# A change to a kernel

A Trainium2 kernel in raw Bass. Each change is traced through the code before it is run; then its result is given, and at the end why.

## The inputs

From the reference program:

~~~python
D_MODEL = 1024
BATCH = 1
SEQ = 256
DEPTH = 4
N_MIXERS = 3
N_A = (DEPTH + 2) // 3
N_B = (DEPTH + 1) // 3
N_C = DEPTH // 3
N_HEADS = 16
HEAD_DIM = D_MODEL // N_HEADS
D_FF = ((8 * D_MODEL // 3 + 127) // 128) * 128
ROPE_THETA = 500000.0
ROT_DIM = HEAD_DIM // 4
Q_BLOCK = 128
EPS = 1e-6
NEG = -1e30
MOBA_BLOCK = 256
MOBA_TOPK = 3
MOBA_Q_CHUNK = 32
MLA_Q_RANK = 384
MLA_KV_RANK = 256
MLA_NOPE = 64
MLA_ROPE = 32
MLA_V = 64
MLA_IN = MLA_Q_RANK + MLA_KV_RANK + MLA_ROPE
DEPTH_2 = 2
H_A = 4
DH_A = 64
W_A = H_A * 2 * DH_A
ROPE_THETA_2 = 10000.0
H_B = 8
N_B_2 = 64
W_B = H_B * N_B_2
R_W = 64
R_A = 64
R_G = 160
RWKV_LN_EPS = 64e-5
H_C = 4
DK_C = 128
DV_C = 128
W_C = H_C * DK_C
HGRN_CHUNK = 32
D_FF_2 = 2816
N_MOD = 9
P_A = 3 * W_A
P_B = 3 * W_B + R_W + R_A + R_G
P_C = 4 * W_C
P_G = 3 * D_MODEL
P_TOTAL = P_A + P_B + P_C + P_G
_drawn_inputs = setup_inputs
def setup_inputs(seed=0):
    out = dict(first_inputs(seed))
    for name, value in second_inputs(seed + 1).items():
        if name != "x":
            out[name + "_2"] = value
    return out
def setup_inputs(seed=0):
    import zlib
    import numpy as np
    out = dict(_drawn_inputs(seed))
    spreads = {}
    factors = {'norm_ffn1': 3.247,
     'norm_ffn2': 3.848,
     'mla_q_norm': 8.0,
     'mla_kv_norm': 8.0,
     'final_norm': 2.759,
     'norm_w_2': 6.021,
     'qk_norm_w_2': 22.105,
     'lambda_qk_2': 5.908,
     'subln_w_2': 200.0,
     'rwkv_w2_2': 4.087,
     'rwkv_a0_2': 8.0,
     'rwkv_k_k_2': 200.0,
     'rwkv_k_a_2': 4.399,
     'rwkv_ln_w_2': 200.0,
     'rwkv_ln_b_2': 200.0,
     'hgrn_lower_bounds_2': 8.0,
     'hgrn_norm_w_2': 37.126}
    for name, (base, spread) in spreads.items():
        noise = np.random.default_rng([zlib.crc32(name.encode()), seed]).standard_normal(out[name].shape)
        drawn = base * np.exp(spread * noise) if base else spread * noise
        out[name] = __import__('jax').numpy.asarray(drawn.astype(out[name].dtype))
    for name, factor in factors.items():
        out[name] = (out[name] * factor).astype(out[name].dtype)
    return out
~~~

## The kernel

This version passes the check below. Parts that the changes do not touch are left out, as marked.

~~~python
import math
from contextlib import ExitStack
import numpy as np
import concourse.bass as bass
from concourse import mybir
F32 = mybir.dt.float32
F32R = mybir.dt.float32r
I32 = mybir.dt.int32
ALU = mybir.AluOpType
ACT = mybir.ActivationFunctionType
AX = mybir.AxisListType
P = 128
D = 1024
KC = D // P
SEQ = 256
# ... lines 16 to 35 left out
H_B, N_B = 8, 64
# ... lines 37 to 44 left out
BC = W_B // P
BLK = 64
LEVELS = [1, 2, 4, 8, 16, 32, 64]
# ... lines 48 to 62 left out
class Step:
    def __init__(self, s, j=None):
        self.s, self.j = s, j
    def n(self, per=1, add=0):
        fixed = per * self.s + add
        return fixed if self.j is None else fixed + self.j * (2 * per)
    def half(self, per, add=0):
        fixed = per * (self.s // 2) + add
        return fixed if self.j is None else fixed + self.j * per
# ... lines 72 to 83 left out
    def at(self, layer, name, k=0):
        return self.sem, layer * len(self.order) + self.first[name] + k
    def next(self, name):
        assert self.order[self.raised % len(self.order)] == name, (name, self.raised)
        self.raised += 1
        return self.sem, 1
class Counts:
# ... lines 91 to 103 left out
        self.sb = 0
# ... lines 105 to 114 left out
        self.rows = 0
        self.entries = 0
        self.split = 0
    def dmas(self, w, per):
        first = self.first + (self.first + w.s) % 2
        fixed = DMA * (self.landed[w.odd] + per * ((w.s - first) // 2 + 1))
        return fixed if w.j is None else fixed + w.j * (DMA * per)
# ... lines 122 to 134 left out
def program(nc, A, out):
    ctx = ExitStack()
    with ctx:
        def sb(name, shape, dt=F32):
            return ctx.enter_context(nc.sbuf_tensor(name, shape, dt))
        def sem(name):
            return ctx.enter_context(nc.semaphore(name))
        bank = [ctx.enter_context(nc.psum_tensor(f"bank{i}", [P, 512], F32)) for i in range(8)]
        proj_ps = bank[0:2]
        turn_ps = bank[2]
        down_ps = bank[3:7]
# ... lines 146 to 196 left out
        def view(*shape):
            size = int(np.prod(shape))
            at, place[0] = place[0], place[0] + size
            assert place[0] <= ARENA, place[0]
            flat = arena[:, at:at + size]
            names = "abcd"[:len(shape)]
            return flat if len(shape) == 1 else flat.rearrange(
                f"p ({' '.join(names)}) -> p {' '.join(names)}", **dict(zip(names, shape)))
# ... lines 205 to 207 left out
        ident = sb("ident", [P, P])
# ... lines 209 to 263 left out
            return x_hi_parts[c // BC][:, c % BC, :]
        pair_x_hi_parts = [wproj_hi[i][:, PAIR_COLS:KC * 512].rearrange("p (c s) -> p c s", s=SEQ) for i in range(2)]
        def pair_x_hi(c):
            return pair_x_hi_parts[c // BC][:, c % BC, :]
        def pair_half(half):
# ... lines 269 to 275 stand in the diff
                    modrow[:].rearrange("p a n -> p (a n)")[:, 0:2 * D].rearrange("p (c n) -> p c n", c=KC)]
        mod_acc = [mod_zone[:, 2 * D + b * 256:2 * D + (b + 1) * 256] for b in range(3 * W_B // 256)]
        mod_acc += [modrow[:].rearrange("p a n -> p (a n)")[:, 2 * D + b * 256:2 * D + (b + 1) * 256]
                    for b in range(MOD_TILES - len(mod_acc))]
        prod_mask = sb("prod_mask", [P, 2, 2, P])
# ... lines 281 to 293 left out
        rw_r, rw_k, rw_v_, rw_a = (view(BC, SEQ) for _ in range(4))
        rw_kk, rw_p, rw_t0, rw_t1, rw_t2 = (view(BC, SEQ) for _ in range(5))
# ... lines 296 to 306 left out
        inverses = [view(2, 4, BLK) for _ in range(4)]
        diag, part = ([view(4, BLK) for _ in range(4)] for _ in range(2))
# ... lines 309 to 311 left out
        y_sb = [view(4, BLK) for _ in range(4)]
# ... lines 313 to 316 left out
            return mats_first[:, 4 * u:4 * u + 4, kind] if u < 2 else late_mats[u - 2][:, :, kind]
        rows_of = [slice(0, BLK), slice(BLK, P)]
        solve_ps = (aux_ps, down_ps[1])
        place[0] = 0
# ... lines 321 to 327 stand in the diff
        mla_c = view(NT, MLA_IN)
        q_raw = modrow[:, 0, :]
        f_raw = lora_w[:, 0:2, :].rearrange("p a n -> p (a n)")
        g_raw = oT[1][:].rearrange("p c s -> p (c s)")
# ... lines 332 to 336 left out
        f_in = [[sem(f"ffn_in{odd}_{half}") for half in range(2)] for odd in range(2)]
        cols_hi, cols_lo = sem("cols_hi"), sem("cols_lo")
        pair_in = [[sem(f"pair_in{odd}_{half}") for half in range(2)] for odd in range(2)]
# ... lines 340 to 375 left out
        tiles = range(NT)
        LV = len(LEVELS) - 2
# ... lines 378 to 389 left out
        n_lv = len(LEVELS) + 1
        hg_abs, hg_ln = Events(sem("hgrn_abs"), ("abs", 1)), Events(sem("hgrn_ln"), ("ln", 1))
        hb_abs, hb_ln = Events(sem("hgrn_abs_lb"), ("abs", 1)), Events(sem("hgrn_ln_lb"), ("ln", 1))
        hg_ex = Events(sem("hgrn_exp"), ("ex", n_lv))
        hg_x = Events(sem("hgrn_x"), ("x", n_lv))
        hg_upd = Events(sem("hgrn_upd"), ("upd", n_lv))
        hg_acc = Events(sem("hgrn_acc"), ("acc", n_lv + 1))
        hg_s = Events(sem("hgrn_s"), ("s", n_lv + 1))
        hg_o = Events(sem("hgrn_o"), ("o", n_lv + 1))
# ... lines 399 to 405 left out
        hy_in = [[sem(f"hybrid_in{which}_{half}") for half in range(2)] for which in range(3)]
# ... lines 407 to 431 left out
        def _(pool):
            nc.gpsimd.memset(ident[:, :], 0.0)
            nc.gpsimd.memset(vec_row[:], 0.0)
            pool.drain()
            nc.gpsimd.affine_select(out=ident[:, :], in_=ident[:, :], compare_op=ALU.not_equal, fill=1.0,
                                    base=0, pattern=[[-1, P]], channel_multiplier=1).then_inc(ident_ready, 1)
            nc.gpsimd.memset(causal[:], 0.0)
            nc.gpsimd.memset(causal_rev[:], 0.0)
            nc.gpsimd.memset(pastneg[:], 0.0)
# ... lines 441 to 447 stand in the diff
                                    compare_op=ALU.is_ge, fill=0.0, base=0, pattern=[[-1, 2], [0, 64]],
                                    channel_multiplier=0)
            nc.gpsimd.affine_select(out=headsum[:].rearrange("p (a b) -> p a b", a=2)[64:128],
                                    in_=headsum[:].rearrange("p (a b) -> p a b", a=2)[64:128],
# ... lines 452 to 454 left out
            nc.gpsimd.affine_select(out=restart[:].rearrange("p (a b) -> p a b", b=BLK),
                                    in_=restart[:].rearrange("p (a b) -> p a b", b=BLK), compare_op=ALU.is_gt,
                                    fill=0.0, base=0, pattern=[[0, SEQ // BLK], [1, BLK]], channel_multiplier=0)
            for kb in range(2):
                for kind in range(2):
# ... lines 460 to 466 stand in the diff
                half = both[:, :, 1, :]
                nc.gpsimd.affine_select(out=half, in_=half, compare_op=ALU.is_ge, fill=0.0, base=0,
                                        pattern=[[-2 * m, nb], [0, m]], channel_multiplier=1)
                pool.drain()
                nc.gpsimd.affine_select(out=half, in_=half, compare_op=ALU.is_ge, fill=0.0, base=m - 1,
# ... lines 472 to 478 stand in the diff
            nc.gpsimd.affine_select(out=causal[:], in_=causal[:], compare_op=ALU.is_ge, fill=NEG,
                                    base=0, pattern=[[P, NT], [-1, SEQ]], channel_multiplier=1)
            nc.gpsimd.affine_select(out=causal_rev[:], in_=causal_rev[:], compare_op=ALU.is_ge, fill=NEG,
                                    base=P, pattern=[[-P, NT], [-1, SEQ]], channel_multiplier=1)
# ... lines 483 to 510 left out
            def mod_part(i):
                first, last = i * MOD_TILES, (i + 1) * MOD_TILES
                pool.wait_ge(ff_act, 2 * FF_STEPS * i + 4)
                for k in range(first, last):
                    tile = mod_tile[k % 2]
                    pool.wait_ge(mod_in[k % 2], DMA * (k // 2 + 1))
                    nc.gpsimd.tensor_tensor(tile, tile, cond[:, :].unsqueeze(2).broadcast_to([P, KC, 256]), ALU.mult)
# ... lines 518 to 554 left out
            for l in range(DEPTH_2):
# ... lines 556 to 564 left out
                for s in range(4 * LV):
# ... lines 566 to 570 left out
                    nc.gpsimd.tensor_tensor(part[u], diag[u],
                                            lvl_blocks[:, i + 1, :].unsqueeze(1).broadcast_to([P, 4, BLK]),
# ... lines 573 to 579 left out
        def _(sp):
# ... lines 581 to 584 left out
            def ffn(gate, up, down, lead, after=None, small=None, pairs=None):
                def columns(f, w, d, gate=gate, up=up, dst=None, behind_ffn=True):
                    if dst is None:
# ... lines 588 to 593 left out
                    for half in range(2):
                        rows = slice(half * BC, (half + 1) * BC)
                        for k, src in enumerate((gate, up)):
# ... lines 597 to 607 left out
                def load(f, w, d):
                    columns(f.plus(1), w.plus(1), d.plus(1), behind_ffn=f.j is not None or f.s > 0 or not lead)
                    rows(f, d)
                    if small is not None and f.j is None and f.s == 0:
# ... lines 612 to 614 left out
                if after is not None:
                    columns(Step(0), Step(n.load + FF_STEPS), Step(n.ffn + FF_STEPS), *after)
                if pairs is not None:
# ... lines 618 to 630 left out
            def heads_in_halves(w_qkv, i, w):
# ... lines 632 to 634 left out
                for half in range(2):
                    chunks = slice(half * BC, (half + 1) * BC)
# ... lines 637 to 666 left out
            def gate_block(l, b, w, lo):
# ... lines 668 to 670 left out
                elif b == 2:
                    sp.wait_ge(proj_done, 2 * (st.s - 2) + 2)
                elif b == 4:
                    sp.wait_ge(*hg_o.at(l, "o", n_lv - 1))
# ... lines 675 to 680 left out
                for half in range(2):
                    chunks = slice(half * kc // 2, (half + 1) * kc // 2)
# ... lines 683 to 689 left out
            def small_loads():
# ... lines 691 to 711 left out
                sp.dma_start(grow[:, :], A["final_norm"].rearrange("(a d) -> a d", a=1).broadcast_to([P, D])).then_inc(const_in, DMA)
                sp.dma_start(freq[:, :], A["rope_freq"].rearrange("(a d) -> a d", a=1).broadcast_to([P, NROPE])).then_inc(const_in, DMA)
                sp.dma_start(qkw[:].rearrange("p a b c -> p (a b c)"), A["qk_norm_w_2"].rearrange("a b c -> (a b c)").unsqueeze(0)
                              .broadcast_to([P, DEPTH_2 * 2 * DH_A])).then_inc(const_in, DMA)
                sp.dma_start(lqk[:].rearrange("p a b c -> p (a b c)"), A["lambda_qk_2"].rearrange("a b c -> (a b c)").unsqueeze(0)
                              .broadcast_to([P, DEPTH_2 * 4 * DH_A])).then_inc(const_in, DMA)
            for l in range(DEPTH):
# ... lines 719 to 724 left out
                elif l % 3 == 1:
# ... lines 726 to 733 left out
            for l in range(DEPTH_2):
# ... lines 735 to 740 left out
                for i, name in enumerate(("w_out_a_2", "w_out_b_2", "w_out_c_2")):
# ... lines 742 to 748 left out
        def _(pe):
# ... lines 750 to 805 left out
            def ffn(scaled, then=None, rows={}, besides=None, sums=MOD_COLS):
                def gate_up(st, w, t, mid=None, entering=False):
# ... lines 808 to 810 left out
                    toks = slice(t * P, (t + 1) * P)
# ... lines 812 to 850 left out
                def down(st, first, final, rows=range(NT), chunks=range(2), besides=None):
                    pe.wait_ge(act_split, st.n(1, 1))
                    pe.wait_ge(rows_lo, st.n(1, 1))
                    for t in rows:
                        for c in chunks:
                            for h in range(2):
                                if besides is not None and (c, h) != (chunks[0], 0):
                                    besides()
                                toks = slice((c * NT + t) * P, (c * NT + t + 1) * P)
# ... lines 860 to 924 left out
            def attend(kind, mid=None):
# ... lines 926 to 936 left out
                def rounded_pass(k, t, of_x, of_w):
                    w = load_at(k)
                    toks = slice(t * P, (t + 1) * P)
# ... lines 940 to 943 left out
                    for c in range(KC):
# ... lines 945 to 953 left out
                        last = nc.tensor.matmul(proj_ps[t][:, 0:384], rounded(x), rounded(part[:, c, :]),
                                                start=opens and c == 0, stop=closes and c == KC - 1,
                                                skip_group_check=True)
# ... lines 957 to 1008 left out
                def scores(k):
# ... lines 1010 to 1013 left out
                    def product(hd, t):
                        m = qkT[0:dk, hd] if heads_cat else qkT[DH * hd:DH * (hd + 1), 0]
                        cols, keys = ((slice(SEQ, SEQ + P), P), (slice(0, SEQ), SEQ))[t]
# ... lines 1017 to 1291 left out
            def project_f(blocks, banks=proj_ps, free=False):
                for block in blocks:
                    for half in range(2):
                        project_half(block, half, banks, free)
                    n.loaded(1, 2)
                    n.lin += 1
            def mod_sums(ps, columns=range(MOD_COLS), signal=True):
# ... lines 1299 to 1306 left out
                elif signal and ps is aux_ps:
                    last.then_inc(mod_begun, 1)
            def mod_row(l, k, half):
# ... lines 1310 to 1312 left out
                for c in range(BC):
                    at = (3 * k + 2) * KC + BC * half + c
                    last = nc.tensor.matmul(aux_ps[:, c * P:(c + 1) * P], modcol[:, l, at:at + 1].broadcast_to([P, P]),
                                            ident[:, :], start=True, stop=True)
# ... lines 1317 to 1324 left out
            def rwkv(l):
# ... lines 1326 to 1332 left out
                def lora(c):
                    return slice((c % 2) * SEQ, (c % 2 + 1) * SEQ), slice(c * P, (c + 1) * P), (turn_ps, aux_ps)[c // 2]
                for c in range(BC):
                    dst, cols, g_ps = lora(c)
                    nc.tensor.matmul(down_ps[c // 2][:, dst], lora_w[0:64, 0, cols], rw_xwa[0:64], start=True,
                                     stop=True)
                    nc.tensor.matmul(down_ps[2 + c // 2][:, dst], lora_w[64:128, 0, cols], rw_xwa[64:128],
                                     start=True, stop=True)
                turned()
                for c in range(BC):
                    dst, cols, g_ps = lora(c)
                    nc.tensor.matmul(g_ps[:, dst], lora_w[:, 1, cols], rw_xg1[:], start=(c % 2 == 0), stop=False,
                                     skip_group_check=True)
                for c in range(BC):
                    dst, cols, g_ps = lora(c)
                    last = nc.tensor.matmul(g_ps[:, dst], lora_w[0:32, 2, cols], rw_xg2[0:32], start=False,
                                            stop=(c % 2 == 1), skip_group_check=True)
                last.then_inc(*rw_pe.next("lora"))
                def head_sums(banks):
                    for half in range(2):
                        last = nc.tensor.matmul(banks[half][:, :], headsum[:, :],
# ... lines 1354 to 1356 left out
                def from_state(ps, c, which, start):
                    return nc.tensor.matmul(ps[:, c * P:(c + 1) * P], kr_in[:, c, which, :], state[:, c, :],
                                            start=start and c == 0, stop=not start, skip_group_check=True)
                def of_heads(ps, t, kind, by, start, stop, heads=range(8)):
                    for q in heads:
                        cols = slice(q * N_B, (q + 1) * N_B)
                        last = nc.tensor.matmul(ps[:, cols], mats(t, q)[:, kind], by[:, cols], start=start and q == 0, stop=stop,
                                                skip_group_check=True)
                    return last
                def block_times(t, blk):
                    name, rows = ("first", "u")[blk], rows_of[blk]
                    for g in range(2):
                        if blk:
                            pe.wait_ge(*rw_v.at(l, f"step{t}", g))
                        for q in range(4 * g, 4 * g + 4):
                            cols = slice(q * N_B, (q + 1) * N_B)
                            at = slice((4 * blk + q % 4) * N_B, (4 * blk + q % 4 + 1) * N_B)
# ... lines 1374 to 1376 left out
                def first_moved(t):
                    for g in range(2):
                        pe.wait_ge(*rw_v.at(l, f"neg{t}", g))
                        for q in range(4 * g, 4 * g + 4):
                            cols = slice(q * N_B, (q + 1) * N_B)
                            at = slice(q % 4 * N_B, (q % 4 + 1) * N_B)
                            last = nc.tensor.matmul(solve_ps[g][BLK:P, at], mats(t, q)[0:BLK, 2, BLK:P], u_neg[0:BLK, cols],
                                                    start=True, stop=True)
                        last.then_inc(*rw_pe.next(f"moved{t}"))
                def state_part(which, by):
                    for c in range(BC):
                        cols = slice(c * P, (c + 1) * P)
                        last = nc.tensor.matmul(down_ps[0][:, cols], kb_tok[:, which, cols], by[:, cols],
                                                start=which == 0 and c == 0, stop=which == 1, skip_group_check=True)
# ... lines 1391 to 1400 left out
                for t in range(NT):
                    for c in range(BC):
                        last = nc.tensor.transpose(down_ps[t][:, c * P:(c + 1) * P], rw_v_[:, c, t * P:(t + 1) * P],
                                                   ident[:, :])
# ... lines 1405 to 1413 left out
                for c in range(BC):
                    nc.tensor.transpose(down_ps[2][:, c * P:(c + 1) * P], k_end[:, c, :], ident[:, :])
                    last = nc.tensor.transpose(down_ps[3][:, c * P:(c + 1) * P], b_end[:, c, :], ident[:, :])
                last.then_inc(*rw_pe.next("kb_turn"))
                pe.wait_ge(*rw_act.at(l, "kb_c"))
                for k in range(0, 16, 2):
# ... lines 1420 to 1423 left out
                    for a, sources in enumerate(((kh, k1), (bh, b1))):
                        for blk, src in enumerate(sources):
                            lo = t * P + blk * BLK
                            for odd, rows in enumerate(rows_of):
                                ps = down_ps[(q + odd) % 4][:, :].rearrange("p (a b n) -> p a b n", a=2, b=2)
                                last = nc.tensor.matmul(ps[:, a, :, blk * BLK:(blk + 1) * BLK],
                                                        src[rows, c, t * P:(t + 1) * P],
                                                        kr_all[rows, c, :, lo:lo + BLK], start=True, stop=True)
# ... lines 1432 to 1437 left out
                for u in range(4):
# ... lines 1439 to 1443 left out
                    for q in range(4):
                        for rows in rows_of:
                            last = nc.tensor.matmul(y_ps[u][rows, q * BLK:(q + 1) * BLK], inverses[u][rows, 0, q, :],
                                                    ident_blocks[rows, :], start=True, stop=True)
                    last.then_inc(*rw_pe.next("x0"))
                def product_with_inverse(s):
# ... lines 1450 to 1455 left out
                    for q in range(4):
                        for rows in rows_of:
                            last = nc.tensor.matmul(y_ps[u][rows, q * BLK:(q + 1) * BLK], part[u][rows, q, :],
                                                    inverses[u][rows, 1, q, :], start=True, stop=True)
                    last.then_inc(*rw_y.next("y"))
                def corrections(s):
                    i, u = divmod(s, 4)
                    pe.wait_ge(*rw_act.at(l, "yc", s))
                    for q in range(4):
                        for rows in rows_of:
                            last = nc.tensor.matmul(down_ps[u][rows, q * BLK:(q + 1) * BLK], y_sb[u][rows, q, :],
                                                    inverses[u][rows, 0, q, :], start=True, stop=True)
                    if i < LV - 1:
                        for q in range(4):
                            for rows in rows_of:
                                last = nc.tensor.matmul(down_ps[u][rows, (4 + q) * BLK:(5 + q) * BLK],
# ... lines 1472 to 1508 left out
            def first_gate_rows(l, t, ps, chunks=range(KC)):
                which, count = hybrid_landed(l, 0)
                rhs = wproj[Step(n.load).odd][:, :].rearrange("p (c n) -> p c n", c=KC)
                for c in chunks:
                    if t == 0 and c % (KC // 2) == 0:
                        pe.wait_ge(hy_in[which][c // (KC // 2)], count)
                    last = nc.tensor.matmul(ps[:, :], xT[:, c, t * P:(t + 1) * P], rhs[:, c, :],
                                            start=(c == 0), stop=(c == KC - 1), skip_group_check=True)
                if chunks[-1] == KC - 1:
                    last.then_inc(proj_done, 1)
            def split_linear(l, b, x, w_x, kc, mid=None):
# ... lines 1520 to 1523 left out
                def products(t, of_x, of_w, start, stop):
                    for c in range(kc):
                        if t == 0 and c % (kc // 2) == 0:
# ... lines 1527 to 1529 left out
                            elif of_w == "lo":
                                pe.wait_ge(hy_lo, split_count(l, b) + 1 + half)
                        if t == 0 and w_x[of_x] is not None and (of_x, of_w) != ("hi", "lo") and c % (kc // len(w_x[of_x])) == 0:
                            pe.wait_ge(*w_x[of_x][c // (kc // len(w_x[of_x]))])
                        last = nc.tensor.matmul(proj_ps[t][:, :], rounded(x_of[of_x][:, c, t * P:(t + 1) * P]),
                                                rounded(w_of[of_w][:, c, :]), start=start and c == 0,
                                                stop=stop and c == kc - 1, skip_group_check=True)
# ... lines 1537 to 1544 left out
                if mid is not None:
                    mid()
                products(1, "lo", "hi", False, True).then_inc(proj_done, 1)
                n.loaded(1, 0)
                n.lin += 1
            def hgrn(l):
                def values(i):
# ... lines 1552 to 1568 stand in the diff
                n.lin += 1
                pe.wait_ge(*rw_v.at(l, "ln"))
# ... lines 1571 to 1599 stand in the diff
            def hybrid(l):
                attend_diff(l, lambda: turn_x(1, True))
                rwkv(l)
                hgrn(l)
# ... lines 1604 to 1620 left out
            def turn_vectors():
                pe.wait_ge(masks_ready, 1)
                pe.wait_ge(rest_in, REST_DMAS * DMA)
                for i, rows in list(enumerate(VEC_ROWS))[1:]:
                    last = nc.tensor.transpose(aux_ps[:, (i - 1) * P:(i - 1) * P + rows], vec_row[0:rows, i, :],
                                               ident[0:rows, 0:rows])
# ... lines 1627 to 1629 left out
            nc.tensor.transpose(turn_ps[:, 0:VEC_1_ROWS], vec_row[0:VEC_1_ROWS, 0, :],
                                ident[0:VEC_1_ROWS, 0:VEC_1_ROWS]).then_inc(vec_turned, 1)
# ... lines 1632 to 1650 left out
        def _(act):
            n = Counts()
            def square(t, final=False):
                if n.hidden == 0:
                    act.wait_ge(x_in, DMA)
                elif final:
# ... lines 1657 to 1661 left out
            def round_x(t, gain, parts=x_hi_parts):
                scale, bias = gain
                toks = slice(t * P, (t + 1) * P)
                for h in range(2):
                    n.turned += 1
                    act.wait_ge(x_turned, n.turned)
                    if bias is not None and h == 1:
                        n.full += 1
                        act.wait_ge(x_full, n.full)
                    for c in range(BC):
                        k = BC * h + c
                        dst, src = rounded(parts[h][:, c, toks]), down_ps[2 * t + h][:, c * P:(c + 1) * P]
                        if bias is None:
# ... lines 1675 to 1679 left out
            def round_columns(f, w, src=None, parts=range(2)):
                src = wproj[w.odd] if src is None else src
                for half in parts:
                    act.wait_ge(f_in[f.odd][half], f.half(2 * DMA, 2 * DMA))
                    cols = slice(half * BC * 512, (half + 1) * BC * 512)
# ... lines 1685 to 1693 left out
            def copy_odd(kc, gain=None, bias=None, dst=xT):
                for g in range(1, (kc + 1) // 2, 2):
                    act.wait_ge(tr_odd, n.odd + 1)
                    for c in range(2 * g, min(2 * g + 2, kc)):
                        src = aux_ps[:, (c - 2 * g) * SEQ:(c - 2 * g + 1) * SEQ]
                        if gain is None:
                            last = nc.scalar.copy(dst[:, c, :], src)
                        elif bias is None:
# ... lines 1702 to 1754 left out
            def evacuate(i, w, t, dst, width, scale=None):
# ... lines 1756 to 1758 left out
                if scale is None:
# ... lines 1760 to 1768 left out
            def attend(kind):
# ... lines 1770 to 1808 left out
                def weights(k, hd):
# ... lines 1810 to 1813 left out
                    for t, cols in ((1, slice(0, SEQ)), (0, slice(SEQ, SEQ + P))):
# ... lines 1815 to 1833 left out
                for k in range(pairs):
# ... lines 1835 to 1845 left out
                    elif kind == "moba":
# ... lines 1847 to 1965 left out
            def keep(dst, banks, halves):
                for half in halves:
                    act.wait_ge(proj_done, 2 * n.load + 1 + half)
                    nc.scalar.copy(dst[:, half * 512:(half + 1) * 512], banks[half][:, :]).then_inc(ln_ev, 1)
# ... lines 1970 to 1972 left out
            def rwkv(l):
# ... lines 1974 to 2034 left out
                for u in range(4):
                    act.wait_ge(*rw_pe.at(l, "x0", u))
                    nc.scalar.copy(inverses[u][:, 1].rearrange("p q n -> p (q n)"),
                                   y_ps[u][:, 0:4 * BLK]).then_inc(*rw_act.next("x0c"))
                for s in range(4 * LV):
                    act.wait_ge(*rw_y.at(l, "y", s))
                    nc.scalar.copy(y_sb[s % 4].rearrange("p q n -> p (q n)"),
                                   y_ps[s % 4][:, 0:4 * BLK]).then_inc(*rw_act.next("yc"))
# ... lines 2043 to 2058 left out
            def hgrn(l):
# ... lines 2060 to 2064 left out
                nc.scalar.activation(h_t, h_t, ACT.Ln, bias=1.0).then_inc(*hg_ln.next("ln"))
# ... lines 2066 to 2069 left out
                if l > 0:
# ... lines 2071 to 2073 left out
                    nc.scalar.activation(h_t, h_t, ACT.Ln, bias=1.0).then_inc(*hb_ln.next("ln"))
# ... lines 2075 to 2099 left out
                act.wait_ge(*hg_o.at(l, "o", n_lv))
# ... lines 2101 to 2209 left out
        def _(v):
# ... lines 2211 to 2229 left out
            def take_x(t, gain, hi_parts=None, rest=True):
                scale, bias = gain
                toks = slice(t * P, (t + 1) * P)
# ... lines 2233 to 2264 left out
            def rest_of_x(t, hi_parts=x_hi_parts):
                toks = slice(t * P, (t + 1) * P)
                v.drain()
                for h in range(2):
                    n.rounded += 1
                    v.wait_ge(x_rounded, 4 * n.rounded)
                    V.tensor_tensor(rounded(x_lo[:, BC * h:BC * (h + 1), toks]), xT[:, BC * h:BC * (h + 1), toks],
                                    hi_parts[h][:, :, toks], ALU.subtract).then_inc(x_split, 1)
# ... lines 2273 to 2387 left out
            def attend(kind):
# ... lines 2389 to 2393 left out
                def prepare(k):
# ... lines 2395 to 2403 left out
                    else:
# ... lines 2405 to 2408 left out
                        keys = buf[:, :, 192:448].rearrange("p t (m d) -> p t m d", d=P)
# ... lines 2410 to 2619 left out
            def mla(then):
# ... lines 2621 to 2630 left out
                kr = mla_c[:, :, MLA_IN - MLA_ROPE:MLA_IN].unsqueeze(2)
                half = MLA_ROPE // 2
                y = kr_sb[:, :, :].unsqueeze(2)
# ... lines 2634 to 2666 left out
            def decays(l):
                V.memset(hs, 0.0)
                v.wait_ge(*hg_ln.at(l, "ln"))
                V.scalar_tensor_tensor(hf, f_raw.rearrange("p (c s) -> p c s", c=BC), 0.0, h_t, ALU.min, ALU.subtract)
                if l > 0:
                    v.wait_ge(*hg_in.at(l, "in"))
                    v.drain()
                    for c in range(BC):
                        V.tensor_scalar(hf[:, c], hf[:, c], lows[:, 4, c:c + 1], None, ALU.add)
                        V.tensor_scalar(hk[:, c], hk[:, c], lows[:, 2, c:c + 1], None, ALU.mult)
                    v.drain()
                    V.tensor_scalar(h_t, hf, -1.0, None, ALU.mult)
                    v.drain()
                    V.tensor_tensor(h_t, h_t, hf, ALU.max).then_inc(*hb_abs.next("abs"))
            def rwkv(l):
# ... lines 2682 to 2697 left out
                for i in range(1, len(RWKV_ORDER)):
# ... lines 2699 to 2703 left out
                    elif i == 2:
# ... lines 2705 to 2724 left out
                p_blk = rw_p.rearrange(flat).rearrange("p (g h j) -> p g h j", h=2, j=BLK)
                k1_blk = k1.rearrange(flat).rearrange("p (g h j) -> p g h j", h=2, j=BLK)
                total = p_blk[:, :, :, BLK - 1:BLK].broadcast_to([P, 2 * BC, 2, BLK])
                V.tensor_tensor(k1_blk[:, :, 0], total[:, :, 0], p_blk[:, :, 0], ALU.subtract)
                V.tensor_scalar(k1_blk[:, :, 1], p_blk[:, :, 1], -1.0, None, ALU.mult)
                V.tensor_tensor(k_end[:, :, BLK:P], rw_p[:, :, P - 1:P].broadcast_to([P, BC, BLK]),
                                rw_p[:, :, BLK:P], ALU.subtract)
                v.drain()
                V.tensor_tensor(k_end[:, :, 0:BLK], k1[:, :, 0:BLK], rw_p[:, :, P - 1:P].broadcast_to([P, BC, BLK]),
                                ALU.add)
                first = rw_p[:, :, P + BLK - 1:P + BLK].broadcast_to([P, BC, BLK])
                V.tensor_copy(kr_in[:, :, 0, 0:BLK], kr_all[:, :, 0, P:P + BLK])
                V.tensor_copy(kr_in[:, :, 1, 0:BLK], rw_p[:, :, P:P + BLK])
                V.tensor_tensor(kr_in[:, :, 0, BLK:P], kr_all[:, :, 0, P + BLK:SEQ], first, ALU.add)
                V.tensor_tensor(kr_in[:, :, 1, BLK:P], rw_p[:, :, P + BLK:SEQ], first, ALU.add)\
# ... lines 2740 to 2766 left out
                for u in range(4):
                    v.wait_ge(*rw_act.at(l, "diag", u))
                    V.tensor_tensor(inverses[u][:, 0], diag[u], lvl_blocks[:, 0, :].unsqueeze(1).broadcast_to([P, 4, BLK]),
                                    ALU.mult)
                v.drain()
                for u in range(4):
                    V.tensor_tensor(inverses[u][:, 0], ident_blocks[:, :].unsqueeze(1).broadcast_to([P, 4, BLK]),
                                    inverses[u][:, 0], ALU.subtract).then_inc(*rw_v.next("xt"))
                for s in range(4 * LV):
                    v.wait_ge(*rw_z.at(l, "z", s))
                    width = (2 if s < 4 * (LV - 1) else 1) * 4 * BLK
                    x = inverses[s % 4].rearrange("p w q n -> p (w q n)")[:, 0:width]
                    V.tensor_tensor(x, x, down_ps[s % 4][:, 0:width], ALU.subtract).then_inc(*rw_v.next("x"))
                first, second = rows_of
                for t in range(NT):
                    if t == 1:
                        v.wait_ge(*rw_pe.at(l, "state"))
                        V.tensor_tensor(state, down_ps[0][:, :].rearrange("p (c n) -> p c n", n=P),
                                        headsum[:, :].unsqueeze(1).broadcast_to([P, BC, P]), ALU.mult)\
                            .then_inc(*rw_v.next("state_c"))
                    groups = [slice(4 * g * N_B, 4 * (g + 1) * N_B) for g in range(2)]
                    low, high = slice(0, 4 * N_B), slice(4 * N_B, 8 * N_B)
                    for g, cols in enumerate(groups):
                        v.wait_ge(*rw_pe.at(l, f"first{t}", g))
                        V.tensor_scalar(u_neg[first, cols], solve_ps[g][first, low], -1.0, None,
                                        ALU.mult).then_inc(*rw_v.next(f"neg{t}"))
                    for g, cols in enumerate(groups):
                        v.wait_ge(*rw_pe.at(l, f"moved{t}", g))
                        V.tensor_tensor(w_tok[second, cols], w_tok[second, cols], solve_ps[g][second, low],
                                        ALU.add).then_inc(*rw_v.next(f"step{t}"))
                    for g, cols in enumerate(groups):
                        v.wait_ge(*rw_pe.at(l, f"u{t}", g))
                        V.tensor_scalar(u_neg[second, cols], solve_ps[g][second, high], -1.0, None,
# ... lines 2800 to 2802 left out
                V.tensor_scalar(h_t, f_in, -1.0, None, ALU.mult)
                v.drain()
                V.tensor_tensor(h_t, h_t, f_in, ALU.max).then_inc(*hg_abs.next("abs"))
# ... lines 2806 to 2812 left out
                V.tensor_tensor(o, o, stats[0].unsqueeze(3).broadcast_to([P, NT, H_B, N_B]), ALU.subtract)
# ... lines 2814 to 2819 left out
                V.tensor_tensor(o, o, stats[1].unsqueeze(3).broadcast_to([P, NT, H_B, N_B]), ALU.mult)\
# ... lines 2821 to 2834 left out
            def rest_of_block(l, b, halves=range(2)):
# ... lines 2836 to 2838 left out
                for half in halves:
                    v.wait_ge(hy_hi, split_count(l, b) + 1 + half)
                    chunks = slice(half * kc // 2, (half + 1) * kc // 2)
                    V.tensor_tensor(rounded(rest[:, chunks, :]), raw[:, chunks, :], block_hi(b)[:, chunks, :],
                                    ALU.subtract).then_inc(hy_lo, 1)
            def hgrn(l):
# ... lines 2845 to 2847 left out
                if l > 0:
                    v.wait_ge(*hb_ln.at(0, "ln"))
                    V.scalar_tensor_tensor(hf, hf, 0.0, h_t, ALU.max, ALU.add)
                    v.drain()
                    for c in range(BC):
                        V.tensor_scalar(hf[:, c], hf[:, c], lows[:, 0, c:c + 1], None, ALU.add)
                v.drain()
# ... lines 2855 to 2871 stand in the diff
                    if i >= 2:
                        v.wait_ge(*hg_s.at(l, "s", i - 1))
                    e, x, q, k = (halves(y, m) for y in (h_e, h_x[i % 2], hq, hk))
                    V.tensor_tensor(x[:, :, 1], e[:, :, 1], q[:, :, 1], ALU.mult)
                    V.tensor_tensor(x[:, :, 0], e[:, :, 0], k[:, :, 0], ALU.mult).then_inc(*hg_x.next("x"))
                    if i < len(LEVELS):
                        f, g = halves(hf, m), halves(hs, m)
                        shape = [P, BC * SEQ // (2 * m), m]
                        V.tensor_tensor(g[:, :, 0], g[:, :, 0], f[:, :, 1, m - 1:m].broadcast_to(shape), ALU.add)
                        v.drain()
                        V.tensor_tensor(f[:, :, 1], f[:, :, 1], f[:, :, 0, m - 1:m].broadcast_to(shape),
# ... lines 2883 to 2886 left out
                take(n_lv)
# ... lines 2888 to 2896 left out
                for half in range(2):
                    chunks = slice(half * BC, (half + 1) * BC)
# ... lines 2899 to 2904 left out
            def finish_hgrn(l):
                o, _ = hgrn_views()
# ... lines 2907 to 2910 left out
                V.tensor_tensor(o, o, ln_rs[:, 0:8].rearrange("p (t h) -> p t h", t=NT).unsqueeze(3)
                                .broadcast_to([P, NT, H_C, DK_C]), ALU.mult).then_inc(*hg_out.next("out"))
                v.wait_ge(*parts_hi.at(l, "o1"))
                V.tensor_tensor(rounded(o_lo[1][:]), oT[1][:], o_hi[1][:], ALU.subtract).then_inc(*parts_lo.next("o1"))
            def last_outputs(l):
                for g, (ps, copied) in enumerate(((turn_ps, ev_even), (aux_ps, ev_odd))):
# ... lines 2917 to 2926 left out
            def hybrid(l, then):
# ... lines 2928 to 2930 left out
                for i in range(3):
                    for h, (lo, width) in enumerate(WO_BLOCKS):
# ... lines 2933 to 2935 left out
                        for t in range(NT):
                            if t == 0 and b == 0:
                                v.wait_ge(first_gate_ready, l + 1)
                            elif t == 0:
# ... lines 2940 to 2980 left out
            def take_vectors():
                v.wait_ge(vec_turned, 2)
                v.wait_ge(masks_ready, 1)
                for i, rows in list(enumerate(VEC_ROWS))[1:]:
# ... lines 2985 to 2988 left out
            def positions():
# ... lines 2990 to 2992 left out
                for stack, (a, b) in enumerate(((0, split), (split, NROPE))):
# ... lines 2994 to 3146 left out
~~~

## The check

Each version is built for the chip and then run in the instruction-level simulator with its race detector on. The run must end, and the outputs must be finite and agree with the reference within bounds. A version can fail by a data race, a semaphore race, a deadlock, NaN or inf, wrong values, a read of memory that it has not written, or a refusal by the build. The simulator fills memory that was never written with NaN and refuses most reads of bytes that still belong to an earlier tile.

## Change 1, to the kernel above

~~~diff
--- before.py
+++ after.py
@@ -269,7 +269,7 @@
             return slice(half * PAIR_COLS // 2, (half + 1) * PAIR_COLS // 2)
         gate = sb("gate", [P, NT, 512])
         lora_w = sb("lora_w", [P, 3, W_B])
-        lvl = sb("lvl", [P, len(LEVELS), P])
+        lvl = lora_w[:].rearrange("p a n -> p (a n)")[:, 0:(len(LEVELS) - 1) * P].rearrange("p (i n) -> p i n", n=P)
         lvl_blocks = sb("lvl_blocks", [P, len(LEVELS) - 1, BLK])
         ident_blocks = sb("ident_blocks", [P, BLK])
         mod_tile = [mod_zone[:, 0:2 * D].rearrange("p (c n) -> p c n", c=KC),
@@ -321,7 +321,7 @@
         hq, hk, hf, hs = (view(BC, SEQ) for _ in range(4))
         h_t, h_e = view(BC, SEQ), view(BC, SEQ)
         h_x = [view(BC, SEQ) for _ in range(2)]
-        h_part = [view(8, P), h_t.rearrange("p c s -> p (c s)").rearrange("p (q n) -> p q n", n=P)]
+        h_part = [view(8, BLK) for _ in range(2)]
         h_cross = view(4, P)
         h_g = view(NT, W_C)
         h_v = modrow[:, 2, :].rearrange("p (t n) -> p t n", t=NT)
@@ -441,7 +441,7 @@
             nc.gpsimd.memset(ones[:, :], 1.0)
             nc.gpsimd.memset(minus_half[:, :], -0.5)
             for filled in (headsum, restart, prod_mask, lvl):
-                nc.gpsimd.memset(filled[:], 1.0)
+                nc.gpsimd.memset(filled[:] if filled is not lvl else lvl, 1.0)
             pool.drain()
             nc.gpsimd.affine_select(out=headsum[:].rearrange("p (a b) -> p a b", a=2)[0:64],
                                     in_=headsum[:].rearrange("p (a b) -> p a b", a=2)[0:64],
@@ -460,7 +460,7 @@
                     m = prod_mask[:, kb, kind, :]
                     nc.gpsimd.affine_select(out=m, in_=m, compare_op=ALU.is_ge, fill=0.0, base=kind - 1,
                                             pattern=[[1, P]], channel_multiplier=-1)
-            for i, m in enumerate(LEVELS):
+            for i, m in enumerate(LEVELS[:-1]):
                 nb = P // (2 * m)
                 both = lvl[:, i, :].rearrange("p (g h j) -> p g h j", g=nb, h=2)
                 nc.gpsimd.memset(both[:, :, 0, :], 0.0)
@@ -472,7 +472,7 @@
                                         pattern=[[2 * m, nb], [0, m]], channel_multiplier=-1)
             pool.drain()
             for rows in rows_of:
-                nc.gpsimd.tensor_copy(lvl_blocks[rows], lvl[rows, 0:len(LEVELS) - 1, rows])
+                nc.gpsimd.tensor_copy(lvl_blocks[rows], lvl[rows, :, rows])
                 pool.drain()
                 nc.gpsimd.tensor_copy(ident_blocks[rows], ident[rows, rows])
                 pool.drain()
@@ -1552,17 +1552,30 @@
                     pe.wait_ge(*hg_acc.at(l, "acc", i))
                     if i == 0:
                         pe.wait_ge(ln_ev, 2 * n.lin)
+                    low, high = rows_of
                     for t in range(NT):
                         for c in range(BC):
                             cols = slice(c * P, (c + 1) * P)
-                            if i < n_lv:
-                                last = nc.tensor.matmul(proj_ps[t][:, cols], h_part[i % 2][:, 2 * c + t, :], h_v[:, t, cols],
-                                                        start=(i == 0 and c == 0),
-                                                        stop=(t == 0 and i == n_lv - 1 and c == BC - 1))
+                            if i < n_lv - 1:
+                                for rows in rows_of:
+                                    last = nc.tensor.matmul(proj_ps[t][rows, cols], h_part[i % 2][rows, 2 * c + t, :],
+                                                            h_v[rows, t, cols], start=(i == 0 and c == 0), stop=False,
+                                                            skip_group_check=True)
+                            elif i == n_lv - 1:
+                                last = nc.tensor.matmul(proj_ps[t][high, cols], h_part[i % 2][low, 2 * c + t, :],
+                                                        h_v[low, t, cols], start=False, stop=(t == 0 and c == BC - 1),
+                                                        skip_group_check=True)
                             elif t == 1:
                                 last = nc.tensor.matmul(proj_ps[t][:, cols], h_cross[:, c, :], h_v[:, 0, cols],
                                                         start=False, stop=(c == BC - 1))
                     last.then_inc(*hg_o.next("o"))
+                def block_scores(i, keys, queries):
+                    for q in range(8):
+                        for half, rows in enumerate(rows_of):
+                            lo = (2 * (q % 2) + half) * BLK
+                            last = nc.tensor.matmul(down_ps[i % 4][rows, q * BLK:(q + 1) * BLK], keys[:, q // 2, lo:lo + BLK],
+                                                    queries[:, q // 2, lo:lo + BLK], start=True, stop=True)
+                    last.then_inc(*hg_s.next("s"))
                 pe.wait_ge(*rw_act.at(l, "oc0"))
                 first_gate_rows(l, 1, proj_ps[0])
                 n.loaded(1, 0)
@@ -1571,29 +1584,27 @@
                 turn(BC)
                 pe.wait_ge(*hg_in.at(l, "in"))
                 pe.wait_ge(*hg_upd.at(l, "upd"))
-                for q in range(8):
-                    c, toks = q // 2, slice((q % 2) * P, (q % 2 + 1) * P)
-                    last = nc.tensor.matmul(down_ps[q // 4][:, (q % 4) * P:(q % 4 + 1) * P], hk[:, c, toks],
-                                            hq[:, c, toks], start=True, stop=True)
-                last.then_inc(*hg_s.next("s"))
+                block_scores(0, hk, hq)
                 for i in range(n_lv):
                     pe.wait_ge(*hg_x.at(l, "x", i))
-                    if i >= 1:
-                        pe.wait_ge(*hg_acc.at(l, "acc", i - 1))
-                    if i == 0:
+                    x = h_x[i % 2]
+                    if i >= 3:
+                        pe.wait_ge(*hg_acc.at(l, "acc", i - 3))
+                    if i == 2:
                         pe.wait_ge(ln_ev, 2 * n.lin - 1)
-                    x = h_x[i % 2]
-                    banks = down_ps[2:4] if i % 2 == 0 else down_ps[0:2]
-                    if i < len(LEVELS):
+                    if i < len(LEVELS) - 1:
+                        block_scores(i + 1, x, x)
+                    elif i == len(LEVELS) - 1:
                         for q in range(8):
-                            c, toks = q // 2, slice((q % 2) * P, (q % 2 + 1) * P)
-                            last = nc.tensor.matmul(banks[q // 4][:, (q % 4) * P:(q % 4 + 1) * P], x[:, c, toks],
-                                                    x[:, c, toks], start=True, stop=True)
+                            c, lo = q // 2, q % 2 * P
+                            last = nc.tensor.matmul(down_ps[(i + 1) % 4][0:BLK, q * BLK:(q + 1) * BLK], x[:, c, lo:lo + BLK],
+                                                    x[:, c, lo + BLK:lo + P], start=True, stop=True)
+                        last.then_inc(*hg_s.next("s"))
                     else:
                         for c in range(BC):
-                            last = nc.tensor.matmul(banks[0][:, c * P:(c + 1) * P], x[:, c, 0:P], x[:, c, P:SEQ],
+                            last = nc.tensor.matmul(down_ps[(i + 1) % 4][:, c * P:(c + 1) * P], x[:, c, 0:P], x[:, c, P:SEQ],
                                                     start=True, stop=True)
-                    last.then_inc(*hg_s.next("s"))
+                        last.then_inc(*hg_s.next("s"))
                     values(i)
                 values(n_lv)
                 pe.wait_ge(*hg_oc.at(l, "oc"))
@@ -2855,17 +2866,17 @@
                 v.sem_inc(*hg_upd.next("upd"))
                 def take(i):
                     v.wait_ge(*hg_s.at(l, "s", i))
-                    banks = down_ps[0:2] if i % 2 == 0 else down_ps[2:4]
+                    src = down_ps[i % 4]
+                    if 2 <= i < n_lv:
+                        v.wait_ge(*hg_o.at(l, "o", i - 2))
                     if i == n_lv:
-                        last = V.tensor_copy(h_cross.rearrange("p c n -> p (c n)"), banks[0][:, :])
+                        last = V.tensor_copy(h_cross.rearrange("p c n -> p (c n)"), src[:, :])
+                    elif i == n_lv - 1:
+                        last = V.tensor_copy(h_part[i % 2][0:BLK].rearrange("p q n -> p (q n)"), src[0:BLK, :])
                     else:
-                        m = ident[:, :] if i == 0 else lvl[:, i - 1, :]
-                        if i >= 2:
-                            v.wait_ge(*hg_o.at(l, "o", i - 2))
-                        for half in range(2):
-                            last = V.tensor_tensor(h_part[i % 2][:, 4 * half:4 * half + 4],
-                                                   banks[half][:, :].rearrange("p (q n) -> p q n", n=P),
-                                                   m.unsqueeze(1).broadcast_to([P, 4, P]), ALU.mult)
+                        m = ident_blocks[:, :] if i == 0 else lvl_blocks[:, i - 1, :]
+                        last = V.tensor_tensor(h_part[i % 2], src[:, :].rearrange("p (q n) -> p q n", n=BLK),
+                                               m.unsqueeze(1).broadcast_to([P, 8, BLK]), ALU.mult)
                     last.then_inc(*hg_acc.next("acc"))
                 for i, m in enumerate(LEVELS + [P]):
                     v.wait_ge(*hg_ex.at(l, "ex", i))
~~~

### Trace

1. Hunks in order.
   - `lvl` becomes a view of `lora_w`, 6·128 = 768 of 1536 words per partition.
   - `h_part` becomes two `view(8, BLK)` and no longer uses `h_t`.
   - The Pool memset takes the view, the level loop drops m = 64, and the copy to `lvl_blocks` takes all six levels.
   - PE `values` writes `proj_ps[t]` in 64-row blocks. `block_scores` is new and writes one bank, `down_ps[i % 4]`.
   - The PE loop changes its `hg_acc` and `ln_ev` waits and its banks.
   - DVE `take` reads one bank, masks with `ident_blocks` or `lvl_blocks`, and copies without a mask for i = 7 and 8.

2. Counts. `LEVELS` has 7 entries, so `n_lv` = 8. `hg_s` has 9 raises per layer: one from `block_scores(0, hk, hq)` and one in each of 8 trips. In trips 0 to 5 it comes from inside `block_scores(i + 1, x, x)`, and in trips 6 and 7 from the explicit `last.then_inc(*hg_s.next("s"))`. The total is 9. `hg_acc` gets one per take, 0 to 8, and `hg_o` one per `values`, 0 to 8. All match the declared `n_lv + 1`.

3. Is the arena disturbed? Old `h_part[0]` took 8·128 = 1024 words. Two views of 8·64 take 1024, so `h_cross`, `h_g` and later views keep their places. `h_part[1]` lies in the back half of the old `h_part[0]`. That region was already written at the old take(0), and the new first write to it is the later take(1). The alias with `h_t` disappears, which removes a hazard.

4. Are the masks right? `lvl[:, i, :]` for m up to 32 groups 2m ≤ 64 columns, so its nonzero part lies in the two diagonal 64-blocks. `lvl_blocks[rows]` holds `lvl[rows, :, rows]`, shape [64, 6, 64] on both sides. take(1) uses level 0 and take(6) uses level 5 (m = 32). take(0) uses `ident_blocks`, from `ident[rows, rows]`. The broadcast [P, 8, 64] matches `src` rearranged from 512 columns. Pool still drains before and after the copies.

5. Scores by hand. q = 5: c = 2, t = 1. Half 0 has lo = 128 and half 1 has lo = 192. The output is `down_ps[i % 4][rows, 320:384]`, with K = 128 and M = 64, starting at partition 0 or 64. These are legal column-tile starts by the Trainium skill's TensorE page. Each product has start and stop and disjoint columns or quadrants. A later `first_mm` clears bits, not data, so completed results stay.

6. Level m = 64, trip i = 6: the bank is 7 % 4 = 3, rows 0:64, keys `x[:, c, lo:lo + BLK]`, queries the next 64 columns. x holds e·k in the first half and e·q in the second, so this is exactly what the dropped mask kept. take(7) copies only `src[0:BLK, :]`, the rows that were written. `values(7)` reads `h_part[1][low, ...]`, `h_v[low, t]` and adds to `proj_ps[t][high]`: keys in the first 64, queries in the second. Stale high rows of `h_part[1]` are not read.

7. Cross level, trip i = 7: the bank is 8 % 4 = 0, all 512 columns. take(8) copies `down_ps[0]` to `h_cross`. `values(8)` reads it for t = 1. Correct.

8. Accumulation bits. `values(0)`: c = 0, low rows, start clears quadrants 0 and 1. High rows, start clears 2 and 3. c = 1 to 3 go without start onto clear bits and overwrite. From i = 1 all add. Row blocks are different quadrants, so neither start clears the other. Level 7 adds to high only, and for t = 0 the low rows never receive a stop. The PSUM page says `last_mm` has no observable effect, and the products carry `skip_group_check=True`.

9. Does the cross product at i = 8 mind? It has `start=False` and no skip flag, while the opening products now carry the flag. Numerically it adds on set bits. Whether the group check records openings made under the flag is not shown, and the Trainium skill does not say. It remains an open risk.

10. Do row tiles collide? In one `values`, rows 0:64 feed output 0:64 and rows 64:128 feed output 64:128: the same bank but different quadrants, which the PSUM page measures as safe between engines and does not name as a collision for row tiles. At i = 7 row tile 0 writes `[high]`, last written by row tile 64 in `values(6)`. The full-height cross scores of trip 7 lie between them. TensorE matmuls start and complete in program order, so the sums land in order.

11. Reuse of score banks. Scores 4 in trip 3 overwrite bank 0 after `hg_acc` 0, which is take(0). Scores 8 in trip 7 overwrite bank 0 after `hg_acc` 4, which is take(4). The removed `acc i - 1` wait is already met in `values(i - 1)`, earlier in PE order. DVE reads bank i % 4 while PE may write (i+1) % 4 or later ones: never the same bank.

12. First use of banks 1, 2 and 3. Banks 0 and 1 were written before the loop in the old code with the same preceding waits. The old trip 0 waited `ln_ev >= 2 * n.lin - 1` before banks 2 and 3. Now scores 2 use bank 2 in trip 1 and scores 3 use bank 3 in trip 2, both behind the `ln_ev >= 2 * n.lin` wait of `values(0)` in trip 0. Is the evacuated bank number 3? The call of `first_gate_rows` for t = 0 is left out. One raise counts one bank's copy (`keep` raises once per half). The placement fits bank 3, but the line is unseen.

13. Reuse of `h_part`. take(2) waits `hg_o` 0, take(7) waits `hg_o` 5, the last reader of slot 1. `h_x[i % 2]` keeps its wait on `hg_s` i-1, whose scores read x of i-2. The first trips: PE raises s0, then waits x0; DVE forms x0 without needing PE beyond that; PE gives s1, then waits acc 0; take(0) needs s0 only. Last: take(7) needs s7, raised in trip 6 before `values(6)`; take(8) needs s8, raised before `values(7)`. No cycle appears.

14. `lvl` inside `lora_w`. Pool writes and reads it at kernel start; later owners include the lora loads and `f_raw`. The load line is left out. Hybrid loads come behind the four first-stack layers, whose work consumes masks made by Pool after these copies. If the first load sits there, it is ordered by that chain. Definition order is fine: `lora_w` stands one line above `lvl`. The memset receives the access pattern itself.

15. Weighing. Values, counts, bank rotation and slot reuse close on printed lines. The first uses of `down_ps[2]` and `down_ps[3]` in the loop come behind the `ln_ev` wait of `values(0)`. The riskiest places left are the unseen `lora_w` load and the group check at the cross product. No printed line shows a failure, so the forecast is a pass.

Verdict before the run: it passes the check (chance of passing: 75 in 100).

### Result

The version failed with a data race.

~~~text
PsumBankConflict: PSUM bank conflict (core 0): PE WRITE(bank0) and the earlier PE WRITE(bank0) both use PSUM bank 0, partitions 64-95, and nothing orders them: the earlier instruction is PE instruction #11207 and engine PE is only synchronized with PE instructions through #11199. PSUM collision: two Tensor Engine matmuls from different row tiles (stationary operands at SBUF partitions 64 and 0, tiling mode 64x64) write the same PSUM bank quadrant (partitions 64-127 and 64-127) without ordering. The PE array runs different row tiles of one tiling mode concurrently; on trn2 this is NRT error 1004 (PSUM_COLLISION) at 4 or more fp32 columns per matmul and silently wrong sums at 1-2 columns.
Prior Instruction I-13297 :  PE Matmult out=[dt.float32@bank0_set+33152:[[512, 64], [1, 128]]] in=[dt.float32@modrow_set+199040:[[3072, 64], [1, 128]], dt.float32@arena_set+1302912:[[20224, 64], [1, 64]]] start_tensor_calc=False stop_tensor_calc=False tile_size=(64, 64) tile_position=(64, 64) 
Current Instruction I-13313 :  PE Matmult wait:S[hgrn_acc]>=8 out=[dt.float32@bank0_set+32768:[[512, 64], [1, 128]]] in=[dt.float32@modrow_set+2048:[[3072, 64], [1, 128]], dt.float32@arena_set+8704:[[20224, 64], [1, 64]]] start_tensor_calc=False stop_tensor_calc=False tile_size=(64, 64) tile_position=(0, 64) 
~~~

## Why change 1 failed

Another version passed the same check. Against the failing version:

~~~diff
--- before.py
+++ after.py
@@ -1553,6 +1553,8 @@
                     if i == 0:
                         pe.wait_ge(ln_ev, 2 * n.lin)
                     low, high = rows_of
+                    if i == n_lv - 1:
+                        pe.wait_ge(*hg_o.at(l, "o", i - 1))
                     for t in range(NT):
                         for c in range(BC):
                             cols = slice(c * P, (c + 1) * P)
@@ -1566,8 +1568,9 @@
                                                         h_v[low, t, cols], start=False, stop=(t == 0 and c == BC - 1),
                                                         skip_group_check=True)
                             elif t == 1:
-                                last = nc.tensor.matmul(proj_ps[t][:, cols], h_cross[:, c, :], h_v[:, 0, cols],
-                                                        start=False, stop=(c == BC - 1))
+                                for rows in rows_of:
+                                    last = nc.tensor.matmul(proj_ps[t][rows, cols], h_cross[:, c, rows], h_v[:, 0, cols],
+                                                            start=False, stop=(c == BC - 1), skip_group_check=True)
                     last.then_inc(*hg_o.next("o"))
                 def block_scores(i, keys, queries):
                     for q in range(8):
~~~

The message names two PE matmuls that write `proj_ps[0]` (bank 0), partitions 64-127, in tiling mode 64x64: the earlier at tile (64, 64), the current at (0, 64), waiting `hgrn_acc >= 8`. The earlier is the `high` product of a trip below `n_lv - 1`. Its output spans 128 columns, and its offset 33152 is 384 words past 32768, so c = 3; the bank gives t = 0. Its arena operand lies in slot 0 of `h_part`, just below the slot 1 start that the current one reads, so i is even. That fits the last write of `values(6)` to bank 0; the t = 1 products of `values(6)`, on bank 1, follow it. The current one is c = 0, t = 0 of `values(7)`: `proj_ps[t][high, cols]` from `h_part[i % 2][low, ...]`. Rows 64-127 feed the first, rows 0-63 the second, and both write the same bank quadrants. PE's wait on `hg_acc` proves that DVE took scores, not that `values(6)` ended.

The PSUM page says different row tiles must not access one bank at the same time, and measures error 1004 at 4 or more columns; here there are 128. This kernel was not run on a chip, so whether this pair ends with that error there is not shown.

`pe.wait_ge(*hg_o.at(l, "o", i - 1))` at i = 7 waits for the last matmul of `values(6)` and cures this. The second hunk splits the cross product by `rows`, with full K; whether it was needed no run shown settles.

The trace in hindsight. Step 10 went wrong. It saw that "row tile 0 writes `[high]`, last written by row tile 64 in `values(6)`", then closed on "TensorE matmuls start and complete in program order, so the sums land in order". That order does not keep two row tiles from writing together: the PSUM page says that different row tiles cannot access one bank at the same time and leaves synchronization to software, and the TensorE page shows row tiles starting about 4 ns apart. It also leaned on the full-height cross scores of trip 7 between them, which is no semaphore wait on `hg_o`. The printed `values` has no such wait, only `hg_acc` and, at i = 0, `ln_ev`.

Step 10 also said the page "does not name as a collision for row tiles" the same bank with different quadrants; that overstates the page, whose quoted rule for row tiles names the whole bank and is not limited to a quadrant. The page's measured case is one bank × quadrant, the message does not blame the different-quadrant writes, and the passing version keeps them. Step 9's open question about the group check on the cross product is not settled by this result; the passing version adds `skip_group_check=True` there and splits it by rows. Step 15 ranked other places above the real one, and its "No printed line shows a failure" was false: the printed `values` already showed the two row tiles with no wait between them.

To carry over. When a matmul is cut so that its contraction rows and its output rows fall in different halves, list every earlier write to the same PSUM bank quadrant from another row tile and require a completion wait between them; TensorE program order does not suffice.
